# A change to a kernel

A Trainium2 kernel in Tile. Each change is traced through the code before it is run; then its result is given, and at the end why.

## The inputs

From the reference program:

~~~python
D_MODEL = 1024
BATCH = 1
SEQ = 1024
DEPTH = 2
N_MIXERS = 2
D_TOK = 3 * D_MODEL // 4
D_MEM = D_MODEL - D_TOK
HG_EXPAND = 128
HG_HEADS = D_TOK // HG_EXPAND
HG_VDIM = D_TOK // HG_HEADS
HG_CHUNK = 64
GM_CHUNK = 128
GM_GROUPS = 6
GM_GDIM = D_TOK // GM_GROUPS
MEM_LEN = 256
MEM_HEADS = 4
MEM_HDIM = D_MEM // MEM_HEADS
D_FF = -(-8 * D_MODEL // (3 * 256)) * 256
N_A = (DEPTH + 1) // 2
N_B = DEPTH // 2
EPS = 1e-6
kernel_name = "hybrid_hgrn2_gmlp_memxattn"
_first_inputs = setup_inputs
_narrow_inputs = setup_inputs
_drawn_inputs = setup_inputs
def setup_inputs(seed: int = 0) -> dict:
    key = jax.random.key(seed)
    ks = jax.random.split(key, 20)
    f32 = jnp.float32
    def nrm(k, shape, s):
        return jax.random.normal(k, shape, f32) * s
    return {
        "x": nrm(ks[0], (BATCH, SEQ, D_MODEL), 1.0),
        "mem": nrm(ks[1], (BATCH, MEM_LEN, D_MODEL), 1.0),
        "mix_norm": 1.0 + nrm(ks[2], (DEPTH, D_MODEL), 0.02),
        "mem_norm": 1.0 + nrm(ks[3], (DEPTH, D_MODEL), 0.02),
        "w_mem_kv": nrm(ks[4], (DEPTH, D_MODEL, 2 * D_MEM), D_MODEL ** -0.5),
        "w_out": nrm(ks[5], (DEPTH, D_TOK + D_MEM, D_MODEL), (D_TOK + D_MEM) ** -0.5),
        "hg_w_in": nrm(ks[6], (N_A, D_MODEL, 4 * D_TOK + D_MEM), D_MODEL ** -0.5),
        "hg_lb": nrm(ks[7], (DEPTH + 1, D_TOK), 0.5),
        "hg_onorm": 1.0 + nrm(ks[8], (N_A, D_TOK), 0.02),
        "gm_w_in": nrm(ks[9], (N_B, D_MODEL, 2 * D_TOK + D_MEM), D_MODEL ** -0.5),
        "gm_ln_g": 1.0 + nrm(ks[10], (N_B, D_TOK), 0.02),
        "gm_ln_b": nrm(ks[11], (N_B, D_TOK), 0.02),
        "gm_ws": nrm(ks[12], (N_B, GM_GROUPS, GM_CHUNK, GM_CHUNK), GM_CHUNK ** -0.5),
        "gm_bs": 1.0 + nrm(ks[13], (N_B, GM_GROUPS, GM_CHUNK), 0.02),
        "ffn_norm": 1.0 + nrm(ks[14], (DEPTH, D_MODEL), 0.02),
        "w_ffn_in": nrm(ks[15], (DEPTH, D_MODEL, 2 * D_FF), D_MODEL ** -0.5),
        "w_ffn_out": nrm(ks[16], (DEPTH, D_FF, D_MODEL), D_FF ** -0.5),
        "final_norm": 1.0 + nrm(ks[17], (D_MODEL,), 0.02),
    }
def setup_inputs(seed=0):
    import zlib
    import numpy as np
    out = dict(_first_inputs(seed))
    spreads = {}
    factors = {'mem_norm': 8.0,
     'hg_onorm': 5.107,
     'gm_ln_g': 8.0,
     'gm_ln_b': 8.0,
     'gm_bs': 6.528,
     'ffn_norm': 2.962,
     'final_norm': 2.87}
    for name, (base, spread) in spreads.items():
        noise = np.random.default_rng([zlib.crc32(name.encode()), seed]).standard_normal(out[name].shape)
        drawn = base * np.exp(spread * noise) if base else spread * noise
        out[name] = __import__('jax').numpy.asarray(drawn.astype(out[name].dtype))
    for name, factor in factors.items():
        out[name] = (out[name] * factor).astype(out[name].dtype)
    return out
def setup_inputs(seed=0):
    out = dict(_narrow_inputs(seed))
    wider = {'gm_ln_g': 8.31, 'gm_ln_b': 8.3, 'gm_bs': 6.9, 'final_norm': 3.23}
    for name, times in wider.items():
        mean = out[name].mean()
        out[name] = (mean + times * (out[name] - mean)).astype(out[name].dtype)
    return out
def setup_inputs(seed=0):
    import zlib
    import numpy as np
    out = dict(_drawn_inputs(seed))
    spreads = {}
    factors = {}
    for name, (base, spread) in spreads.items():
        noise = np.random.default_rng([zlib.crc32(name.encode()), seed]).standard_normal(out[name].shape)
        drawn = base * np.exp(spread * noise) if base else spread * noise
        out[name] = __import__('jax').numpy.asarray(drawn.astype(out[name].dtype))
    for name, factor in factors.items():
        out[name] = (out[name] * factor).astype(out[name].dtype)
    return out
~~~

## The kernel

This version passes the check below. Parts that the changes do not touch are left out, as marked.

~~~python
from contextlib import ExitStack
import numpy as np
import concourse.bass as bass
import concourse.tile as tile
from concourse import mybir
from concourse._compat import with_exitstack
F32 = mybir.dt.float32
F32R = mybir.dt.float32r
U8 = mybir.dt.uint8
AF = mybir.ActivationFunctionType
ALU = mybir.AluOpType
AX = mybir.AxisListType
P = 128
D = 1024
S = 1024
HALF = 512
KB = D // P
D_TOK = 768
D_MEM = 256
HEADS = 6
M = 256
F_BLOCKS = 22
D_FF = F_BLOCKS * P
EPS = 1e-6
LEVELS = 7
EXACT = 2
MAIN_AHEAD = 2
LN_EXP_SET = 6
MEM_TAGS = [
# ... lines 30 to 32 left out
C_MIX, C_MEMN, C_FFN, C_FIN, C_ON, C_LNG, C_LNB, C_LB = 0, 16, 32, 48, 56, 62, 68, 74
N_COLS = 92
U_KV = [0, 4]
U_V0 = 8
U_HEAD = 14
U_QM = [32, 40]
U_V1 = 34
U_U = 42
U_WO = [48, 56]
U_FI = [64, 130]
U_FO = [108, 174]
N_UNITS = 196
@with_exitstack
def trunk(ctx: ExitStack, tc: tile.TileContext, xT, memT, wu, cols, wT, bs, ident_in, out):
    nc = tc.nc
    const = ctx.enter_context(tc.tile_pool(name="const", bufs=1))
    xp = ctx.enter_context(tc.tile_pool(name="xp", bufs=16))
    hp = ctx.enter_context(tc.tile_pool(name="hp", bufs=32))
    wp = ctx.enter_context(tc.tile_pool(name="wp", bufs=1))
    nrm = ctx.enter_context(tc.tile_pool(name="nrm", bufs=14))
    ps_mm = ctx.enter_context(tc.tile_pool(name="ps_mm", bufs=4, space=bass.MemoryType.PSUM))
    ps_sm = ctx.enter_context(tc.tile_pool(name="ps_sm", bufs=4, space=bass.MemoryType.PSUM))
    dram = ctx.enter_context(tc.tile_pool(name="dram", bufs=1, space=bass.MemoryType.DRAM))
    def mm_ps():
        return ps_mm.tile([P, HALF], F32, name="mm", tag="mm")
    def sm_ps():
        return ps_sm.tile([P, HALF], F32, name="sm", tag="sm")
    cl = const.tile([P, N_COLS], F32, name="cl")
    nc.sync.dma_start(out=cl, in_=cols)
    ones_d = const.tile([P, P], F32, name="ones_d")
    nc.vector.memset(ones_d, 1.0 / D)
    ones_v = const.tile([P, P], F32, name="ones_v")
    nc.vector.memset(ones_v, 1.0 / P)
    eps = const.tile([P, 1], F32, name="eps")
    nc.vector.memset(eps, EPS)
    gn = const.tile([P, C_LNG], F32, name="gn")
    nc.vector.tensor_scalar(gn, cl[:, :C_LNG], -0.5, None, op0=ALU.mult)
    def gain(c):
        return gn[:, c : c + 1]
# ... lines 72 to 87 left out
    def fetch_unit():
        u = order[state["fetched"]]
        state["fetched"] += 1
        raws[u] = raw_tile()
        nc.sync.dma_start(out=raws[u], in_=wu[u])
    def load_unit():
        u = order[state["n"]]
        state["n"] += 1
        if u not in raws:
            fetch_unit()
        raw = raws.pop(u)
        halves = [raw[:, i * HALF : (i + 1) * HALF] for i in range(2)]
        ready[u] = [elsewhere[u](x) if u in elsewhere else wsplit(x) for x in halves]
    def raw_tile():
        return wp.tile([P, 1024], F32, name="raw", tag="raw", bufs=3)
    def wsplit(src):
        hi = wp.tile([P, HALF], F32R, name="wh", tag="wh", bufs=9)
        nc.scalar.copy(hi, src)
        lo = wp.tile([P, HALF], F32R, name="wl", tag="wl", bufs=9)
        nc.vector.tensor_tensor(lo, src, hi.bitcast(F32), op=ALU.subtract)
        return hi, lo
    def wcut(w, at, n=P):
        return cut(w[at // HALF], slice(at % HALF, at % HALF + n))
    def unit(u):
        while u not in ready:
            load_unit()
        at = min(order.index(u) + MAIN_AHEAD, len(order) - 1)
        while state["n"] <= at and order[state["n"]] is not None:
            load_unit()
        return ready[u]
    def split(src, pool=hp, tag="h"):
        bufs = {"bufs": 24} if tag == "e" else {}
        hi = pool.tile([P, HALF], F32R, name="hi", tag=tag, **bufs)
        nc.scalar.copy(hi, src)
        lo = pool.tile([P, HALF], F32R, name="lo", tag=tag, **bufs)
        nc.vector.tensor_tensor(lo, src, hi.bitcast(F32), op=ALU.subtract)
        return hi, lo
    def mm3(ps, a, b, first, last):
        (ah, al), (bh, bl) = a, b
        nc.tensor.matmul(ps, ah, bh, start=first, stop=False)
        nc.tensor.matmul(ps, ah, bl, start=False, stop=False)
        nc.tensor.matmul(ps, al, bh, start=False, stop=last)
    def cut(pair, sl):
        return pair[0][:, sl], pair[1][:, sl]
    def fm_unit(u, acts, kbs=range(KB), split_kb=None):
        w = unit(u)
        ps = mm_ps()
        kbs = list(kbs)
        for i, kb in enumerate(kbs):
            mm3(ps, wcut(w, kb * P), acts[kb], i == 0, i == len(kbs) - 1)
        return ps
    def ntile(name):
        return nrm.tile([P, HALF], F32, name=name, tag="n")
    def load_log_tables():
        nc.scalar.add_instruction(
            mybir.InstLoadActFuncSet(name=nc.get_next_instruction_name(), act_func_set_id=LN_EXP_SET, ins=[], outs=[])
        )
    class Sum:
        def __init__(self, adder=None, n=HALF, reload=True, pool=nrm, tag="n", bufs=None):
            self.acc, self.tails, self.adder, self.n, self.reload = None, [], adder or nc.gpsimd, n, reload
            self.count = 0
            self.at = (pool, {"tag": tag} if bufs is None else {"tag": tag, "bufs": bufs})
        def add(self, src, last=False):
            if self.acc is None:
                sq = nrm.tile([P, HALF], F32, name="acc", tag="n")[:, : self.n]
            else:
                sq = self.at[0].tile([P, HALF], F32, name="sq", **self.at[1])[:, : self.n]
# ... lines 155 to 163 left out
        def rstd(self):
            ps = sm_ps()[:, : self.n]
            parts = [self.acc] + self.tails
            for i, x in enumerate(parts):
                nc.tensor.matmul(ps, ones_d, x, start=i == 0, stop=i == len(parts) - 1)
            return rsqrt(ps, self.square, self.n)
        def piece(self, sl):
            r = Sum(self.adder, sl.stop - sl.start, self.reload)
            r.acc = self.acc[:, sl]
            return r
    def rsqrt(ps, after, n=HALF):
        r = nrm.tile([P, HALF], F32, name="r", tag="n")[:, :n]
        a = nrm.tile([P, HALF], F32, name="a", tag="n")[:, :n]
# ... lines 177 to 186 left out
    def normed(xt, r, col, kbs=range(KB)):
        return [pair for _, pair in normed_split([xt[kb] for kb in kbs], r, [col + kb for kb in kbs], lambda: ntile("hf"))]
    def normed_split(xs, r, cols, place, **where):
        res, before = [], None
        for x, c in zip(xs, cols):
            hf = place()
            nc.vector.scalar_tensor_tensor(hf, x, gain(c), r, op0=ALU.mult, op1=ALU.mult)
            if before is not None:
                res.append((before, split(before, **where)))
            before = hf
        return res + [(before, split(before, **where))]
    load_log_tables()
    xin = [[], []]
    def load_x(half, kb):
        t = xp.tile([P, HALF], F32, name="xin", tag="x")
        nc.sync.dma_start(out=t, in_=xT[kb, half])
        xin[half].append(t)
# ... lines 204 to 215 left out
    ident = const.tile([P, P], F32, name="ident")
# ... lines 217 to 219 left out
    def gained(half):
        acts[half] = []
        for kb in range(KB):
            x = xin[half][kb]
            hi = hp.tile([P, HALF], F32R, name="hi", tag="h")
            nc.scalar.activation(hi, x, AF.Copy, scale=gain(C_MIX + kb))
            lo = hp.tile([P, HALF], F32R, name="lo", tag="h")
            nc.vector.scalar_tensor_tensor(lo, x, gain(C_MIX + kb), hi.bitcast(F32), op0=ALU.mult, op1=ALU.subtract)
            acts[half].append((hi, lo))
            sums[half].add(x)
    def norms_in(half):
        r = sums[half].rstd()
        ps = sm_ps()[:, :4]
        for t in range(4):
            nc.tensor.matmul(
                ps[:, t : t + 1], sums[half].acc[:, t * P : (t + 1) * P], ones_d[:, 0:1], start=True, stop=True
            )
        return r, rsqrt(ps, None, 4)
    def norm_in(half, r):
        xs = []
        for kb in range(KB):
            t = ntile("xin")
            nc.sync.dma_start(out=t, in_=xT[kb, half])
            xs.append(t)
        again = iter(xs)
        return [pair for _, pair in normed_split(xs, r, [C_MIX + kb for kb in range(KB)], lambda: next(again))]
    gained(0)
    def together(*chains):
        chains = list(chains)
        while chains:
            chains = [c for c in chains if next(c, chains) is not chains]
    kTs = [None, None]
    def attention(layer, pool, qm, b, half, into):
        both = [[], []]
        q, k = split(qm, nrm, "n"), kTs[layer]
        for tp in range(2):
            for j in range(2):
# ... lines 257 to 264 left out
                st = pool.tile([P, 8], F32, name="st", tag="st", bufs=4)
                nc.vector.tensor_reduce(st[:, 0:2], ps.rearrange("p (i m) -> p i m", i=2), axis=AX.X, op=ALU.max)
                nc.vector.tensor_scalar(st[:, 2:4], st[:, 0:2], -0.125, None, op0=ALU.mult)
                pr = pool.tile([P, 2, M], F32, name="pr", tag="pr", bufs=4)
# ... lines 269 to 279 left out
        for mb in range(2):
            for j in range(2):
# ... lines 282 to 284 left out
                        pt[:, t * P : (t + 1) * P], both[j][t // 2][:, t % 2, mb * P : (mb + 1) * P], ident
                    )
                pts = pool.tile([P, HALF], F32, name="pts", tag="pts", bufs=2)
                nc.scalar.copy(pts, pt)
                nc.tensor.matmul(
                    po[j * 64 : j * 64 + 64, :], vm[layer][:, mb, b * P + j * 64 : b * P + j * 64 + 64], pts,
                    start=(mb == 0), stop=(mb == 1),
                )
                yield
        o = xp.tile([P, HALF], F32, name="mo", tag="x")
        nc.scalar.copy(o, po)
        into[half][6 + b] = o
    def out_proj(layer, ex, heads, x_old, k_order):
        hs = [[None] * KB, [None] * KB]
        for half in range(2):
            for kb in k_order:
                hs[half][kb] = split(heads[half][kb])
        xn = [[None] * KB, [None] * KB]
        sums = [Sum(), Sum()]
        LAG, EARLY = 4, 3
        for d in (2, 3):
            elsewhere[U_WO[layer] + d] = lambda x: split(x, ex, "e")
        seq = [(i, 0) for i in range(LAG)]
        for i in range(KB):
            seq.append((i, 1))
            if i + LAG < KB:
                seq.append((i + LAG, 0))
        a_last = seq.index((KB - 1, 0))
        EARLY_AT = a_last - 2
        for n, (d, half) in enumerate(seq):
            t = xp.tile([P, HALF], F32, name="xn", tag="x")
            tc.keep_in_program_order(nc.sync.dma_start(out=t, in_=x_old[d, half]))
            ps = fm_unit(U_WO[layer] + d, hs[half], k_order)
            nc.vector.tensor_tensor(t, ps, t, op=ALU.add)
            xn[half][d] = t
            sums[half].add(t)
            if n == EARLY_AT:
                quads = [Quad(layer, i, ex) for i in range(EARLY)]
                for name in "12":
                    for q in quads:
                        q.weights(name)
                for q in quads[:2]:
                    q.early_sums()
            if n == a_last:
                ra = sums[0].rstd()
        first = normed_split(
            xn[0], ra, [C_FFN + layer * KB + kb for kb in range(KB)],
            lambda: ex.tile([P, HALF], F32, name="hfa", tag="e", bufs=24),
        )
        return xn, first, sums[1], quads
    class Quad:
        def __init__(self, layer, n, early=None):
            u1 = U_FI[layer] + n // 2 * 4 + n % 2
            r1 = raw_tile()
            nc.sync.dma_start(out=r1, in_=wu[u1])
            self.early = early
            if early is not None and n < 2:
                r2 = [early.tile([P, HALF], F32, name="r2", tag="e", bufs=24) for _ in range(2)]
                for i in range(2):
                    nc.sync.dma_start(out=r2[i], in_=wu[u1 + 2][:, i * HALF : (i + 1) * HALF])
                self.a = {"21": r2[0], "22": r2[1]}
            else:
                self.a = {}
            self.a["11"], self.a["12"] = r1[:, :HALF], r1[:, HALF:]
            self.u2, self.w = u1 + 2, {}
        def second(self):
            r2 = raw_tile()
            nc.sync.dma_start(out=r2, in_=wu[self.u2])
            self.a["21"], self.a["22"] = r2[:, :HALF], r2[:, HALF:]
        def early_sums(self):
            a = self.a
            self.weights("4")
            nc.vector.tensor_tensor(a["22"], a["21"], a["22"], op=ALU.add)
            nc.vector.tensor_tensor(a["21"], a["11"], a["21"], op=ALU.subtract)
            nc.vector.tensor_tensor(a["11"], a["22"], a["11"], op=ALU.subtract)
            nc.vector.tensor_tensor(a["12"], a["12"], a["11"], op=ALU.subtract)
            a["5"], a["7"], a["6"], a["3"] = a["22"], a["21"], a["11"], a["12"]
        def sums(self):
            a = self.a
            a["7"] = ntile("s3")
            nc.vector.tensor_tensor(a["7"], a["11"], a["21"], op=ALU.subtract)
            nc.vector.tensor_tensor(a["21"], a["21"], a["22"], op=ALU.add)
            nc.vector.tensor_tensor(a["11"], a["21"], a["11"], op=ALU.subtract)
            nc.vector.tensor_tensor(a["12"], a["12"], a["11"], op=ALU.subtract)
            a["5"], a["6"], a["3"] = a["21"], a["11"], a["12"]
        def weights(self, names):
            for name in names:
                src = self.a[{"1": "11", "2": "12", "4": "22"}.get(name, name)]
                self.w[name] = split(src, self.early, "e") if self.early is not None and name in "12" else wsplit(src)
        def product(self, name, ps, acts, start=False):
            for i in range(4):
                (ah, al), (bh, bl) = cut(self.w[name], slice(i * P, (i + 1) * P)), acts[i]
                for k, (a, b) in enumerate(((ah, bh), (ah, bl), (al, bh))):
                    nc.tensor.matmul(
                        ps, a, b, start=start and i == 0 and k == 0, stop=i == 3 and k == 2, skip_group_check=True
                    )
        def head(self, acts):
            self.head1(acts)
            self.head2(acts)
        def head1(self, acts):
            self.b = mm_ps()
            self.product("1", self.b, acts["1"], True)
            self.c11 = ntile("c11")
            nc.scalar.copy(self.c11, self.b)
        def head2(self, acts):
            a = mm_ps()
            self.product("2", a, acts["2"], True)
            nc.vector.tensor_tensor(self.c11, a, self.c11, op=ALU.add)
        def step(self, name, acts, early=False):
            if name == "3":
                if early:
                    self.c = sm_ps()
                self.product("3", self.c, acts, early)
                if early:
                    self.p = ntile("c22")
                    nc.scalar.copy(self.p, self.c)
                else:
                    nc.vector.tensor_tensor(self.u, self.c, self.u, op=ALU.add)
            elif name == "5":
                if not early:
                    self.c = sm_ps()
                self.product("5", self.c, acts, not early)
                if early:
                    nc.vector.tensor_tensor(self.p, self.c, self.p, op=ALU.subtract)
                else:
                    self.p = ntile("c22")
                    nc.scalar.copy(self.p, self.c)
            elif name == "6":
                self.product("6", self.b, acts)
                self.u = ntile("c12")
                if early:
                    nc.scalar.copy(self.u, self.b)
                    nc.vector.tensor_tensor(self.u, self.c, self.u, op=ALU.add)
                else:
                    nc.scalar.copy(self.u, self.b)
            elif name == "7":
                self.product("7", self.b, acts)
                nc.vector.tensor_tensor(self.p, self.b, self.p, op=ALU.add)
            else:
                self.product("4", self.b, acts)
    def ffn_in(layer, ex, xn, first, rest, quads, hd):
        col = C_FFN + layer * KB
        t = {"1": [first[i][1] for i in range(4)], "2": [first[4 + i][1] for i in range(4)]}
        def normed_b(kb):
            hf = ntile("hfb")
            nc.vector.scalar_tensor_tensor(hf, xn[1][kb], gain(col + kb), r, op0=ALU.mult, op1=ALU.mult)
            return hf
        def ready_b(name):
            if name == "3":
                b22 = [normed_b(4 + i) for i in range(4)]
                t["b22"] = b22
                t["3"] = [split(x) for x in b22]
            elif name == "5":
                t["b12"] = [normed_b(i) for i in range(4)]
                for i in range(4):
                    nc.vector.tensor_tensor(first[i][0], t["b12"][i], first[i][0], op=ALU.subtract)
                t["5"] = [split(first[i][0]) for i in range(4)]
            elif name == "6":
                for i in range(4):
                    nc.vector.tensor_tensor(first[i][0], t["b22"][i], first[i][0], op=ALU.subtract)
                t["6"] = [split(first[i][0], ex, "e") for i in range(4)]
            elif name == "7":
                for i in range(4):
                    nc.vector.tensor_tensor(t["b12"][i], t["b22"][i], t["b12"][i], op=ALU.subtract)
                t["7"] = [split(t["b12"][i], ex, "e") for i in range(4)]
            else:
                t["4"] = []
                for i in range(4):
                    d = ntile("t4")
                    nc.vector.tensor_tensor(d, first[4 + i][0], first[i][0], op=ALU.subtract)
                    t["4"].append(d)
                t["4"] = [split(x, ex, "e") for x in t["4"]]
        def finish(n, q, gate):
            f = n // 2 * 2
            if gate is None:
                q.c21 = ntile("c21")
                for src, dst in ((q.c11, q.c11), (q.u, q.u), (q.p, q.p), (q.b, q.c21)):
                    nc.scalar.activation(dst, src, AF.Silu)
                return
            places = ((q.c11, gate.c11, f, 0), (q.u, gate.u, f, 1), (q.b, gate.c21, f + 1, 0), (q.p, gate.p, f + 1, 1))
            for src, g, block, half in places:
                nc.vector.tensor_tensor(g, src, g, op=ALU.mult)
                nc.sync.dma_start(out=hd[block, half], in_=g)
        early = quads[:2]
        for i, q in enumerate(quads):
            q.head1(t)
            if i == 0:
                r = rest.rstd()
        for q in quads:
            q.head2(t)
        ahead = iter("35674")
        for _ in range(2):
            name = next(ahead)
            for q in early:
                q.weights(name)
        following = iter("35674")
        ready_b(next(following))
        for name in "35674":
            if name != "4":
                ready_b(next(following))
            if name == "4":
                for q in quads[2:]:
                    q.second()
                    q.early_sums()
            for q in early:
                q.step(name, t[name], True)
            then = next(ahead, "4")
            if then != "4":
                for q in early:
                    q.weights(then)
        finish(0, early[0], None)
        finish(1, early[1], early[0])
        gate = None
        for n in range(2, F_BLOCKS):
            if n < len(quads):
                q = quads[n]
                q.weights("6573")
            else:
                q = Quad(layer, n)
                q.second()
                q.weights("12")
                q.sums()
                q.weights("65734")
                q.head(t)
            for name in "65734":
                q.step(name, t[name])
            finish(n, q, gate)
            gate = q if n % 2 == 0 else None
    def ffn_out(layer, ex, xn, hd, done):
        FH = F_BLOCKS // 2
        LOADS, OPS, CUT = 6, 2, 4
        one, two = slice(0, HALF), slice(HALF, 2 * HALF)
        u0 = U_FO[layer]
        s, t, b12, b22, b21 = ({} for _ in range(5))
        raw, w, h = {}, {}, {}
        sub = lambda o, a, b: nc.vector.tensor_tensor(o, a, b, op=ALU.subtract)
        def hidden(f, half, pool):
            x = pool.tile([P, HALF], F32, name="hid", **({"tag": "h"} if pool is hp else {"tag": "e", "bufs": 24}))
            nc.sync.dma_start(out=x, in_=hd[f, half])
            return x
        def rows(units, cols):
            x = raw_tile().rearrange("p (u c) -> p u c", c=HALF)
            for i, u in enumerate(units):
                nc.sync.dma_start(out=x[:, i], in_=wu[u0 + u][:, cols])
            return [x[:, i] for i in range(len(units))]
        def in_pairs(p, f, cols):
            if f % 2 == 0:
                fs = range(f, min(f + 2, FH))
                for i, r in zip(fs, rows([FH + i for i in fs], cols)):
                    raw[p, i] = r
        def load(p, f):
            if p == "1":
                s[f] = hp.tile([P, HALF], F32, name="s", tag="h")
                nc.sync.dma_start(out=s[f], in_=wu[u0 + f][:, one])
                t[f] = hidden(f, 1, ex)
            elif p == "5":
                raw[p, f] = rows([f, FH + f], two)
                b12[f] = hidden(f, 0, ex)
            elif p == "6":
                b22[f] = hidden(FH + f, 0, hp)
            elif p == "7":
                x = raw_tile()
                nc.sync.dma_start(out=x, in_=wu[u0 + f])
                raw[p, f] = x[:, one], x[:, two]
            else:
                in_pairs(p, f, two if p == "4" else one)
                if p == "2":
                    b21[f] = hidden(FH + f, 1, ex)
        def operands(p, f):
            if p == "1":
                a, b = s[f], t[f]
            elif p == "5":
                a, other = raw.pop((p, f))
                nc.vector.tensor_tensor(a, a, other, op=ALU.add)
                sub(s[f], a, s[f])
                sub(t[f], b12[f], t[f])
                b = t[f]
            elif p == "6":
                sub(t[f], b22[f], t[f])
                a, b = s[f], t[f]
            elif p == "3":
                sub(s[f], raw.pop((p, f)), s[f])
                sub(b12[f], b22[f], b12[f])
                a, b = s[f], b22[f]
            elif p == "7":
                a, other = raw.pop((p, f))
                sub(a, a, other)
                b = b12[f]
            else:
                a, b = raw.pop((p, f)), b21[f]
                if p == "4":
                    sub(b, b, t[f])
            w[p, f], h[p, f] = wsplit(a), split(b)
        steps = [(p, f) for p in "1563724" for f in range(FH)]
        sums = [Sum(), Sum()]
        block = {"1": (0, 1), "5": (1, 0), "6": (0, 0), "3": (0, 0), "7": (1, 0), "2": (0, 1), "4": (1, 1)}
        def product(p, f, d, start, sl=slice(0, HALF)):
            (ah, al), (bh, bl) = cut(w[p, f], slice(d * P, (d + 1) * P)), cut(h[p, f], sl)
            for k, (a, b) in enumerate(((ah, bh), (ah, bl), (al, bh))):
                nc.tensor.matmul(
                    banks[d][:, sl], a, b, start=start and f == 0 and k == 0, stop=f == FH - 1 and k == 2,
                    skip_group_check=True,
                )
        def add(p, d, total, sl=slice(0, HALF), last=False):
            db, half = block[p]
            x = xn[half][4 * db + d][:, sl]
            nc.vector.tensor_tensor(x, banks[d][:, sl], x, op=ALU.add)
            if total is not None:
                total.add(x, last)
        for i in range(LOADS):
            load(*steps[i])
        for i in range(OPS):
            operands(*steps[i])
        for n, (p, f) in enumerate(steps):
            if n + LOADS < len(steps):
                load(*steps[n + LOADS])
            if n + OPS < len(steps):
                operands(*steps[n + OPS])
            if p == "4" and f in (FH - 4, FH - 2) and layer == 0:
                if order[state["n"]] is None:
                    state["n"], state["fetched"] = state["n"] + 1, state["fetched"] + 1
                load_unit()
            if f == 0:
                start = p in "152"
                if p == "1":
                    x_banks = [mm_ps() for _ in range(4)]
                elif start:
                    y_banks = [sm_ps() for _ in range(4)]
                banks = x_banks if p in "1674" else y_banks
            if layer == 1 and p == "4" and f >= CUT:
                if f == FH - 1:
                    for _ in chain:
                        pass
                    for sl in (slice(0, 256), slice(256, HALF)):
                        total = sums[1].piece(sl)
                        for d in range(4):
                            for g in range(CUT, FH):
                                product("4", g, d, start, sl)
                            add("4", d, total, sl, True)
                        for _ in done(1, total.rstd(), sl):
                            pass
                continue
            for d in range(4):
                product(p, f, d, start)
            if f == FH - 1:
                for d in range(4):
                    add(p, d, sums[block[p][1]] if p in "3724" else None)
                if p == "2":
                    chain = done(0, sums[0].rstd(), slice(0, HALF))
            if p == "4" and f > 1:
                next(chain, None)
        def second_half():
            for _ in done(1, sums[1].rstd(), slice(0, HALF)):
                pass
        return second_half
    lb = const.tile([P, HEADS], F32, name="lb")
    oml = const.tile([P, HEADS], F32, name="oml")
    lt = const.tile([P, 24], F32, name="lt")
    l3 = cl[:, C_LB : C_LB + 18].rearrange("p (r h) -> p r h", r=3)
    nc.vector.tensor_tensor(lt[:, :6], l3[:, 0], l3[:, 1], op=ALU.max)
    nc.vector.tensor_tensor(lt[:, :6], lt[:, :6], l3[:, 2], op=ALU.max)
    le = lt[:, 6:24].rearrange("p (r h) -> p r h", r=3)
    for i in range(3):
        nc.vector.tensor_tensor(le[:, i], l3[:, i], lt[:, :6], op=ALU.subtract)
    nc.scalar.activation(lt[:, 6:24], lt[:, 6:24], AF.Exp)
    nc.vector.tensor_tensor(lt[:, :6], le[:, 0], le[:, 1], op=ALU.add)
    nc.vector.tensor_tensor(lt[:, :6], lt[:, :6], le[:, 2], op=ALU.add)
    nc.vector.reciprocal(lt[:, :6], lt[:, :6])
    nc.vector.tensor_tensor(lb, le[:, 0], lt[:, :6], op=ALU.mult)
    nc.vector.tensor_scalar(oml, lb, -1.0, 1.0, op0=ALU.mult, op1=ALU.add)
    heads = [[None] * KB, [None] * KB]
    with tc.tile_pool(name="m0", bufs=1) as mp:
        vt = {}
        def v_pair(pair, halves=(0, 1), rt=None):
            ws = [unit(U_V0 + 2 * pair), unit(U_V0 + 2 * pair + 1)]
            for half in halves:
                tiles = [xp.tile([P, HALF], F32, name="v", tag="x") for _ in range(2)]
                for t in range(4):
                    ps = mm_ps()
                    for kb in range(KB):
                        mm3(
                            ps[:, :256], cut(acts[half][kb], slice(t * P, (t + 1) * P)),
                            wcut(ws[kb // 4], (kb % 4) * 256, 256), kb == 0, kb == KB - 1,
                        )
                    for j in range(2):
                        nc.scalar.activation(
                            tiles[j][:, t * P : (t + 1) * P], ps[:, j * P : (j + 1) * P], AF.Copy,
                            scale=1.0 if rt is None else rt[:, t : t + 1],
                        )
                for j in range(2):
                    vt[2 * pair + j, half] = tiles[j]
        def memory(layer):
            mh = []
            for i in range(4):
                hf = nrm.tile([P, HALF], F32, name="hf", tag="n")
                for j in range(2):
                    sl = slice(j * M, (j + 1) * M)
                    nc.vector.scalar_tensor_tensor(
                        hf[:, sl], mt[i][:, sl], gain(C_MEMN + layer * KB + 2 * i + j), mr, op0=ALU.mult, op1=ALU.mult
                    )
                pair = [
                    mp.tile([P, HALF], F32R, name="mh", tag=MEM_TAGS[layer][2 * i + j][0], bufs=MEM_TAGS[layer][2 * i + j][1])
# ... lines 687 to 694 left out
        for half in range(2):
# ... lines 696 to 699 left out
            for b in range(2):
                t = xp.tile([P, HALF], F32, name="qm", tag="x")
                nc.vector.tensor_tensor(t, pss[b], r, op=ALU.mult)
                qm[b, half] = t
            if half == 0:
# ... lines 705 to 708 left out
                for i in range(4):
                    t = xp.tile([P, HALF], F32, name="memt", tag="x")
# ... lines 711 to 720 left out
        kvs = dram.tile([2, P, 2, M], F32, name="kvs")
        for layer in range(2):
            mh = mhs[layer]
            def macts(kb, c0, n):
                return cut(mh[kb // 2], slice((kb % 2) * M + c0, (kb % 2) * M + c0 + n))
            kt, v = (mp.tile([P, 2, M], F32, name=n, **({} if layer == 0 else {"tag": "pr", "bufs": 4})) for n in ("kt", "vm"))
# ... lines 727 to 747 left out
        mk = mp.tile([P, LEVELS - 2, 256], U8, name="mk")
        for l in range(LEVELS - 2):
            n = 1 << l
            t = mp.tile([P, HALF], F32, name="mkf", tag="pr", bufs=4)[:, :256]
# ... lines 752 to 761 left out
        def head_in(h):
            fs, qs = [], []
            for half in range(2):
                ps = fm_unit(U_HEAD + 3 * h, acts[half])
                f = mp.tile([P, HALF], F32, name="f", tag="f", bufs=4)
# ... lines 767 to 769 left out
            for half in range(2):
                ps = fm_unit(U_HEAD + 3 * h + 1, acts[half])
                q = mp.tile([P, HALF], F32, name="q", tag="q", bufs=4)
# ... lines 773 to 775 left out
        def gate(h):
            for half in range(2):
                ps = fm_unit(U_HEAD + 3 * h + 2, acts[half])
                g = mp.tile([P, HALF], F32, name="g", tag="k", bufs=2)
                nc.scalar.activation(g, ps, AF.Sigmoid)
                nc.vector.tensor_tensor(g, ps, g, op=ALU.mult)
                nc.vector.tensor_tensor(heads[half][h], heads[half][h], g, op=ALU.mult)
        st = {}
        def head_mix(h, half):
            f, q = (x[half] for x in pre[h])
            v = vt[h, half]
            k = mp.tile([P, HALF], F32, name="k", tag="k", bufs=2)
# ... lines 788 to 792 left out
            sc = mp.tile([P, HALF], F32, name="sc", tag="sc", bufs=2)
# ... lines 794 to 801 left out
            for l in range(LEVELS):
# ... lines 803 to 841 left out
                new = mp.tile([P, nb], F32, name=f"tot{l}", tag=f"tot{l}", bufs=2)
# ... lines 843 to 859 left out
            for c in range(4):
# ... lines 861 to 864 left out
                new = mp.tile([P, P], F32, name="s", tag="s", bufs=4)
# ... lines 866 to 874 left out
            sq = nrm.tile([P, HALF], F32, name="sq", tag="n")
# ... lines 876 to 892 left out
    xs = dram.tile([KB, 2, P, HALF], F32, name="xs")
    hd = [dram.tile([F_BLOCKS, 2, P, HALF], F32, name=f"hd{i}") for i in range(2)]
    with tc.tile_pool(name="e0", bufs=1) as ex:
# ... lines 896 to 898 left out
        def to_layer1(half, r, sl):
            for d in range(KB):
                nc.sync.dma_start(out=xs[d, half], in_=xn[half][d])
            nxt[half] = []
            for kb in range(KB):
                nxt[half] += normed(xn[half], r, C_MIX + KB, [kb])
                yield
# ... lines 906 to 908 left out
    with tc.tile_pool(name="m1", bufs=1) as mp:
        for k, part in enumerate((kT, vm)):
            part[1] = mp.tile([P, 2, M], F32, name=f"kv{k}")
            nc.sync.dma_start(out=part[1], in_=kvs[k])
        kTs[1] = split(kT[1].rearrange("p b m -> p (b m)"), nrm, "n")
        vz = [[mp.tile([P, D_TOK], F32, name="vz", tag="vz", bufs=8) for _ in range(4)] for _ in range(2)]
        bn = nrm.tile([P, HALF], F32, name="bn", tag="n")[:, :144].rearrange("p (t c s) -> p t c s", c=3, s=6)
# ... lines 916 to 929 left out
        wt = mp.tile([P, HEADS, P], F32, name="wt")
        nc.sync.dma_start(out=wt, in_=wT)
        tri = nrm.tile([P, HALF], F32, name="tri", tag="n")[:, :P]
# ... lines 933 to 937 left out
        bg = mp.tile([P, HEADS, P], F32, name="bg")
        nc.sync.dma_start(out=bg.rearrange("p g t -> p (g t)"), in_=bs.partition_broadcast(P))
        lb128 = mp.tile([P, HEADS], F32, name="lb128")
# ... lines 941 to 950 left out
        for b in range(2):
            for half in range(2):
                ps = fm_unit(U_QM[1] + b, acts[half])
                t = xp.tile([P, HALF], F32, name="qm", tag="x")
                nc.scalar.copy(t, ps)
                qm[b, half] = t
        mv = mp.tile([P, 8, 2], F32, name="mv")
        for t in range(8):
            nc.vector.bn_aggr(mv[:, t, :], bn[:, t].rearrange("p c s -> p (c s)"))
        va = mp.tile([P, 8], F32, name="va")
        vr = mp.tile([P, 8], F32, name="vr")
# ... lines 962 to 969 left out
        for half in range(2):
# ... lines 971 to 975 left out
            for g in range(HEADS):
# ... lines 977 to 982 left out
                o = xp.tile([P, HALF], F32, name="sv", tag="x")
# ... lines 984 to 989 left out
        for g in range(HEADS):
            for half in range(2):
                ps = fm_unit(U_U + g, acts[half])
                u = nrm.tile([P, HALF], F32, name="sq", tag="n")
# ... lines 994 to 998 left out
    with tc.tile_pool(name="e1", bufs=1) as ex:
        xn, first, rest, quads = out_proj(1, ex, heads, xs, [6, 7, 0, 1, 2, 3, 4, 5])
        ffn_in(1, ex, xn, first, rest, quads, hd[1])
        def final(half, r, sl):
            for d in range(KB):
                o = xn[half][d][:, sl]
                if half == 0:
                    nc.scalar.activation(o, o, AF.Copy, scale=gain(C_FIN + d))
                    nc.gpsimd.tensor_tensor(o, o, r, op=ALU.mult)
                else:
                    nc.vector.scalar_tensor_tensor(o, o, gain(C_FIN + d), r, op0=ALU.mult, op1=ALU.mult)
                nc.sync.dma_start(out=out[d, half, :, sl], in_=o)
                yield
        ffn_out(1, ex, xn, hd[1], final)
def _cols_unit(w, c0):
    return w[:, c0 : c0 + P].reshape(KB, P, P).transpose(1, 0, 2).reshape(P, 1024)
def _moving_units(w, c0):
    a = w[:, c0 : c0 + 256].reshape(2, 4, P, 256).transpose(0, 2, 1, 3)
    return [a[0].reshape(P, 1024), a[1].reshape(P, 1024)]
# ... lines 1018 to 1043 left out
    def col(a):
        return a.reshape(-1, P).T
# ... lines 1046 to 1058 left out
def kernel(**inputs):
# ... lines 1060 to 1063 left out
    for name, a in _pack(inputs).items():
        a = np.ascontiguousarray(a)
        arrays[f"in_{name}_dram"] = a
        args.append(nc.dram_tensor(f"in_{name}_dram", a.shape, mybir.dt.from_np(a.dtype), kind="ExternalInput").ap())
    args.append(nc.dram_tensor("out_0_dram", (KB, 2, P, HALF), F32, kind="ExternalOutput").ap())
# ... lines 1069 to 1074 left out
~~~

## The check

Each version is built for the chip and then run in the instruction-level simulator with its race detector on. The run must end, and the outputs must be finite and agree with the reference within bounds. A version can fail by a data race, a semaphore race, a deadlock, NaN or inf, wrong values, a read of memory that it has not written, or a refusal by the build. The simulator fills memory that was never written with NaN and refuses most reads of bytes that still belong to an earlier tile. Tile gives a tile its slot at its first write; tiles of one tag take their slots in the order in which the code first writes them, while other ready work may be reordered; a deadlock over slots is found when the kernel is built.

## Change 1, to the kernel above

~~~diff
--- before.py
+++ after.py
@@ -482,7 +482,7 @@
         for name in "35674":
             if name != "4":
                 ready_b(next(following))
-            if name == "4":
+            if name == "5":
                 for q in quads[2:]:
                     q.second()
                     q.early_sums()
~~~

### Trace

1. The diff has one hunk, in `ffn_in`: the guard around `for q in quads[2:]: q.second(); q.early_sums()` goes from `name == "4"` (fifth trip) to `name == "5"` (second trip). With `EARLY = 3`, `quads[2:]` is only q2. The block touches tag `raw` (3 slots), tags `wh` and `wl` (9 each), q2's dictionary `a`, one SP DMA, one ScalarE copy and five VectorE ops. It touches no PSUM bank and neither tag `e` nor tag `n`.

2. Does the block still run once, and before its users? "5" occurs once in "35674". The first consumer of q2's sums is `q.weights("6573")` in the later loop at n=2, after all five trips. Keys "6", "5", "7", "3" and `w["4"]` therefore exist there.

3. Are q2's operands intact when overwritten? `early_sums` rewrites `a["11"]` and `a["12"]` in place. Their original values are read by `weights("1")` and `weights("2")`, both issued for all three quads in `out_proj`. `head1` and `head2` read the split copies in `w`. `weights("4")` reads `a["22"]` before `a["22"]` is overwritten. The expressions depend on no acts, so the values do not depend on the trip.

4. Raw slots: q0.r1, q1.r1 and q2.r1 hold all three. `second()` needs a fourth tile. Who frees one?
   - q0's tags "21" and "22" are in `e` tiles, so r1 holds only "11" (which becomes "6") and "12" (which becomes "3").
   - `ahead` gives "3" and "5" before the loop. At the end of trip "3", `next(ahead)` gives "6".
   - Thus at the top of trip "5" q0 has issued `weights("3")`, `("5")` and `("6")`. "6" and "3" are the last reads of q0.r1, and likewise of q1.r1.
   
   The slot is released by instructions already in the code ahead of the DMA. Had the move gone to trip "3", `weights("6")` would still have been behind it; at "5" it is not.

5. Split slots `wh`/`wl`. `weights` for "1" and "2" go to tag `e`; the others use `wsplit`.
   - At trip "5" entry: q0.4, q1.4, then 3, 5 and 6 for two quads, at most 8 live.
   - q2.4 is the ninth and fits even if step "3" has released nothing; earlier `U_WO` pairs are released by matmuls already issued.
   - After step "5", the "3" and "5" pairs are read out. Live: three "4" tiles and two "6" tiles, 5 in all; `weights("7")` brings 7.
   - Trips "6", "7" and "4" request no split slot.
   - At n=2, q0.4 and q1.4 have been consumed, and the live set matches the old one: q2.4 plus four new ones.

6. Could the earlier "4" delay something into a cycle through tag `e`? In trip "6", `ready_b("7")` needs 8 `e` tiles. Of 24: eight `hfa`, twelve from weights 1 and 2, four `r2`. Heads free 12, `weights("5")` frees two and `weights("7")` two, so 16 serve "6" and "7" exactly. This relies on `weights("7")` issued in trip "5", which now queues behind q2.4 in tag order. q2.4 waits on the DMA, which waits on `weights("6")` of an early quad. That needs split slots 7 and 8 and `a["11"]`, all earlier. The chain points backwards only.

7. Queues. The SP DMA now sits earlier, with its wait on the ScalarE copy and VectorE subtract of `weights("6")`. Neither depends on a later SP transfer: `hd` writes begin only in `finish(1, early[1], early[0])`. On ScalarE the q2.4 copy waits for the DMA, delaying later copies without a loop. On VectorE its neighbours, step "5" and `ready_b("6")`, share no tile with q2's sums.

8. Data ordering of the reused raw slot: a DMA write after ScalarE and VectorE reads of q0.r1. The tile release depends on all its accessors, and the write waits on it. The Trainium skill page "DMA: Bandwidth & Descriptors" says only the full completion count means all data landed; the copy reading `a["22"]` depends on that tracked DMA. `wu[self.u2]` is an input that nothing writes.

9. Later raw use: Quad(3).r1 takes the remaining early slot; its `second()` takes one of q2's, freed by `weights("6573")`, issued before. This is unchanged in count.

10. PSUM: no product is moved, so group starts, the shared banks `self.b` and `self.c`, and the accumulation order are unchanged. The moved block's operands are in SBUF at the same shapes.

11. Weighing: the riskiest new access is the SP write of q2's second raw tile in trip "5". It is closed by `if then != "4": ... q.weights(then)` with `then` = "6" at the end of trip "3". Split slots peak at 9 of 9 and drain through step "3". No fault was found; the forecast is that the version passes.

Verdict before the run: it passes the check (chance of passing: 94 in 100).

### Result

The version passed the check.

## Why change 1 passed

A near version deadlocked:

~~~text
DeadlockException: Deadlock detected!
Tile raw_5711 (needed by I-5712, InstDMACopy from kernel.py::352) is waiting for a slot of tag 'raw' (without tag= or offset=, a tile's tag is its name) of pool 'wp' (bufs=3); all of that tag's slots are held by raw_5246, raw_5252, raw_5258.
[cut]
~~~

From that version to this one:

~~~diff
--- before.py
+++ after.py
@@ -483,5 +483,5 @@
             if name != "4":
                 ready_b(next(following))
-            if name == "3":
+            if name == "5":
                 for q in quads[2:]:
                     q.second()
~~~

The change asks for q2's second `raw` tile three trips earlier, and tag `raw` has `bufs=3`. At that point the three `r1` tiles of q0, q1 and q2 fill the tag. An early quad's `r1` is finished with only after its halves "6" and "3" have been split.

`ahead = iter("35674")` gives "3" and "5" before the loop. The end of trip "3" runs `q.weights(then)` with `then` = "6". At the top of trip "5", the last reads of q0's and q1's `r1` are therefore already in the code, ahead of `q.second()`. The write of the new tile waits only on earlier work.

The near version had `if name == "3":`, so `q.second()` came before `weights("6")`. Its message names a DMA's `raw_5711` waiting while `raw_5246`, `raw_5252` and `raw_5258` hold all three slots. These are likely the three `r1` tiles; the message does not name the quads.

The rule comes from the task's statement of Tile: tiles of one tag are first written in code order, and a slot deadlock is found at build. Tags `wh` and `wl` also suffice: two "4" pairs, six early pairs and q2's "4" make 9 of 9 even if nothing has been released.

The trace in hindsight. The forecast was right. Step 4 decided it. It found the three held `raw` slots and the already issued `weights("6")`, and it named trip "3" as the place where the move would fail, which the near version's run bears out. The recounts agree: 8 `wh` pairs before q2's "4" and 9 with it; 5 after step "5" and 7 after `weights("7")`; 24 `e` tiles from 8 `hfa`, 12 splits and 4 `r2`, with 12 + 2 + 2 = 16 released for "6" and "7". The pass settles the doubts of steps 5 and 6 about a slot cycle in the build. The DMA ordering of step 8 is settled for the simulator only; a chip run is not run.

To carry over. When a prefetch into a full tag is moved earlier in an unrolled loop, check that the last read of some held tile of that tag is issued before the new tile's first write, or does not depend on that write by data or by the order of first writes in another tag, and recount the other tags that the moved block requests.
